# A change to a kernel

A Trainium2 kernel in raw Bass. Each change is traced through the code before it is run; then its result is given, and at the end why.

## The inputs

From the reference program:

~~~python
D_MODEL = 2048
BATCH = 1
SEQ = 256
DEPTH = 1
D_INNER_A = 3 * D_MODEL // 2
HEAD_DIM_A = 64
N_HEADS_A = D_INNER_A // HEAD_DIM_A
N_GROUPS_A = 8
HEADS_PER_GROUP = N_HEADS_A // N_GROUPS_A
D_STATE_A = 128
CONV_A = 4
CHUNK = 256
CONV_DIM_A = D_INNER_A + 2 * N_GROUPS_A * D_STATE_A
D_S5 = D_MODEL // 2
S5_GROUP = 16
N_GROUPS_S5 = D_S5 // S5_GROUP
S5_STATE = 64
D_FF = 256 * ((8 * D_MODEL // 3 + 255) // 256)
CONV_FFN = 3
EPS = 1e-6
DT_MIN = 1e-3
DT_MAX = 1e-1
EIG_MAX = -1e-4
IN_COLS = D_INNER_A + CONV_DIM_A + N_HEADS_A + D_S5 + 2 * D_MODEL
kernel_name = "hybrid_ssd_s5_gated_convffn"
~~~

The reference program's inputs, by name, type and shape:

~~~text
x: float32 [1, 256, 2048]
norm_mix_w: float32 [1, 2048]
w_in: float32 [1, 2048, 13360]
conv_a_w: float32 [1, 4, 5120]
conv_a_b: float32 [1, 5120]
dt_bias: float32 [1, 48]
a_log: float32 [1, 48]
d_a: float32 [1, 48]
norm_a_w: float32 [1, 3072]
w_proj_a: float32 [1, 3072, 2048]
s5_lam_re: float32 [1, 64, 64]
s5_lam_im: float32 [1, 64, 64]
s5_log_dt: float32 [1, 64]
s5_b_re: float32 [1, 64, 64, 16]
s5_b_im: float32 [1, 64, 64, 16]
s5_c_re: float32 [1, 64, 16, 64]
s5_c_im: float32 [1, 64, 16, 64]
s5_d: float32 [1, 1024]
w_s5_glu: float32 [1, 1024, 4096]
w_out: float32 [1, 2048, 2048]
norm_ffn_w: float32 [1, 2048]
w_up: float32 [1, 2048, 11264]
conv_ffn_w: float32 [1, 3, 11264]
conv_ffn_b: float32 [1, 11264]
w_down: float32 [1, 5632, 2048]
norm_final_w: float32 [2048]
~~~

## The kernel

This version passes the check below. Parts that the changes do not touch are left out, as marked.

~~~python
import math
from contextlib import ExitStack
import numpy as np
import concourse.bass as bass
from concourse import mybir
F32, F32R, I32 = mybir.dt.float32, mybir.dt.float32r, mybir.dt.int32
ALU, ACTF = mybir.AluOpType, mybir.ActivationFunctionType
ds = bass.ds
P = 128
L = 256
D_MODEL, D_INNER, D_S5, D_FF = 2048, 3072, 1024, 5632
HEADS, GROUPS = 48, 8
HPG = HEADS // GROUPS
HALF = HPG // 2
TPG = D_INNER // GROUPS // P
EPS, EIG_MAX = 1e-6, -1e-4
KT = D_MODEL // P
# ... lines 18 to 20 left out
ML = L + P
PHASES = {"dt": (1, 4, 1), "u": (4, 4, 2), "zx": (24, 4, 4), "bc": (8, 4, 4), "gate": (16, 4, 2),
# ... lines 23 to 37 left out
class Tally:
    def __init__(self, eng, sem):
        self.eng, self.sem, self.n, self.i, self.per, self.start = eng, sem, 0, None, 0, 0
    def enter(self, i, per, first=0):
        self.i, self.per, self.first, self.start = i, per, first, self.n
# ... lines 43 to 45 left out
    def begun(self, ins):
        ins.then_inc(self.sem, 1)
        self.n += 1
    def hold(self, but=0):
        n = self.n - but
        self.eng.wait_ge(self.sem, n if self.i is None else self.i * self.per + (n - self.first * self.per))
    def done(self, ins):
        self.begun(ins)
        self.hold()
def build_program(nc, a, out):
    ctx = ExitStack()
    with ctx:
        base = nc.sbuf_base + -nc.sbuf_base % 64
        room = nc.sbuf_usable_end - base
        K = 1024
# ... lines 61 to 67 left out
        act16 = at("act16", [P, KT, 2 * L], F32R, 48 * K)
        zx = at("zx", [P, 24, 2, L], F32, 80 * K)
# ... lines 70 to 73 left out
        gates = at("gates", [P, 32, L], F32, 128 * K)
# ... lines 75 to 96 left out
        W = 176 * K
        dec = [at(f"dec{k}", [P, HALF, ML], F32, W + k * 4608) for k in range(2)]
        xst = at("xst", [P, TPG, L], F32, W + 9216)
        xtok = at("xtok", [P, 2, HPG * 64], F32, W + 12288)
        cbm = at("cbm", [P, ML], F32, W + 15360)
        mask = at("mask", [P, ML], F32, W + 16896)
        mask_in = at("mask_in", [P, ML], F32, W + 18432)
        ident = at("ident", [P, P], F32, W + 19968)
        dtt = at("dtt", [P, 2, HEADS], F32, W + 20480)
# ... lines 106 to 121 left out
        psum = ctx.enter_context(nc.psum_tensor("psum", [P, 8, 512], F32))
        BU = [psum[:, b, :].rearrange("p (c n) -> p c n", c=2) for b in (4, 6)]
        YS5 = psum[:, 5, 0:L]
        CB, XP = psum[:, 4, 0:ML], [psum[:, 5, 0:ML], psum[:, 6, 0:ML]]
        YY = [psum[:, 7, 0:L], psum[:, 7, L:2 * L], psum[:, 4, 0:L]]
        NS = psum[:, 7, 0:L]
        DTT = psum[:, 5, 0:2 * HEADS].rearrange("p (s h) -> p s h", s=2)
        def sem(name):
            return ctx.enter_context(nc.semaphore(name))
        x_in, w_in, b_in = [[sem(f"{n}{k}") for k in range(4)] for n in ("x_in", "w_in", "b_in")]
        parm_in, s5_in, h_in, out_done, scr_w = map(sem, ("parm_in", "s5_in", "h_in", "out_done", "scr_w"))
        dec_in = [sem("dec_in0"), sem("dec_in1")]
        hi_ready, lo_ready, unit_used, hsum_ready, sum_ready = map(
            sem, ("hi_ready", "lo_ready", "unit_used", "hsum_ready", "sum_ready"))
        dve_step, act_step, pool_step, const_ready = map(sem, ("dve_step", "act_step", "pool_step", "const_ready"))
        xsq_used, xw_ready, xwhi_ready, xwlo_ready, hw_ready, hwhi_ready, hwlo_ready = map(
            sem, ("xsq_used", "xw_ready", "xwhi_ready", "xwlo_ready", "hw_ready", "hwhi_ready", "hwlo_ready"))
        xsq_ready, sq_ready, sqacc_ready, ns_ready, rs_ready, v_ready, vhi_ready, vlo_ready = map(
            sem, ("xsq_ready", "sq_ready", "sqacc_ready", "ns_ready", "rs_ready", "v_ready", "vhi_ready", "vlo_ready"))
        dtp_in, dt_in, dt_exp, dt_row, dt_T, dt_v = map(sem, ("dtp_in", "dt_in", "dt_exp", "dt_row", "dt_T", "dt_v"))
        s5_square, s5_inv, s5p_ready, u_ready, iota_ready, angm_ready = map(
            sem, ("s5_square", "s5_inv", "s5p_ready", "u_ready", "iota_ready", "angm_ready"))
        th_ready, sincos, bu_ready, ang_ready, tab_ready, x5_ready, y5_ready, cz_ready, y5_out, y5_gelu, y5_hi, y5_lo = map(
            sem, ("th_ready", "sincos", "bu_ready", "ang_ready", "tab_ready", "x5_ready", "y5_ready", "cz_ready",
                  "y5_out", "y5_gelu", "y5_hi", "y5_lo"))
        tap_ready = sem("tap_ready")
# ... lines 148 to 155 stand in the diff
        block = ctx.enter_context(nc.Block())
        def col(name, n):
            return parm[:, ds(n + PARM[name], 1)]
        def sums(g, half):
            b = 2 * (g % 2)
            return psum[:, b:b + 2, half * L:half * L + L]
        @block.sync
        def _(sp):
            for c in range(4):
                sp.dma_start(xin[:, 4 * c:4 * c + 4, :], a["x"][:, 4 * c:4 * c + 4, :]).then_inc(x_in[c], 16)
                if c == 0:
                    sp.dma_start(parm[:, :], a["parm"]).then_inc(parm_in, 16)
            for n in range(RING):
                sp.dma_start(raw[:, n, :], a["w_dt"][n]).then_inc(w_in[n], 16)
            sp.dma_start(dtp[0:HEADS, 0:2], a["dtp"]).then_inc(dtp_in, 16)
            sp.dma_start(s5in[:, :, :], a["s5_lam"]).then_inc(s5_in, 16)
            sp.dma_start(craw[:, :, :, :], a["s5_c"]).then_inc(s5_in, 16)
            for name in list(PHASES)[1:]:
                groups, quads, per = PHASES[name]
                with sp.Fori(0, groups // per) as i:
                    for j in range(per * quads):
                        n = UNIT0[name] + j
                        sp.wait_ge(lo_ready, i * (per * quads) + (n - RING + 1))
                        sp.dma_start(raw[:, n % RING, :],
# ... lines 180 to 186 left out
        def _(pool):
# ... lines 188 to 190 left out
            step.done(nc.gpsimd.memset(bz[:, :, :, :], 0.0))
# ... lines 192 to 196 left out
            def load_decay(g, half):
                rows = scr[ds(g * HPG + half * HALF, HALF), :]
                for lo, off in ((0, 0), (P, L)):
                    pool.dma_start(dec[half][:, :, off:off + L - lo],
                                   rows[:, lo:L].rearrange("(o h) n -> o h n", o=1).to_broadcast([P, HALF, L - lo])
# ... lines 202 to 207 left out
            step.done(nc.gpsimd.memset(ident[:, :], 0.0))
            nc.gpsimd.affine_select(out=ident[:, :], in_=ident[:, :], compare_op=ALU.not_equal, fill=1.0, base=0,
                                    pattern=[[-1, P]], channel_multiplier=1).then_inc(const_ready, 1)
            for m, keep in ((mask, ALU.is_gt), (mask_in, ALU.is_ge)):
                step.done(nc.gpsimd.memset(m[:, :], 1.0))
# ... lines 213 to 216 left out
            def both(to, x, c, y, op0, op1):
                step.done(G.tensor_scalar(s5p[:, 20, :], x, c, None, op0))
                step.done(G.tensor_tensor(to, s5p[:, 20, :], y, op1))
            def horner(to, x, coefs):
                step.done(G.tensor_scalar(to, x, coefs[0], None, ALU.mult))
                for c in coefs[1:]:
                    both(to, to, c, x, ALU.add, ALU.mult)
            def mul(to, x, y, op=ALU.mult):
                step.done(G.tensor_tensor(to, x, y, op))
# ... lines 226 to 230 left out
            step.done(G.tensor_scalar(s[0], s5in[:, 0, :], EIG_MAX, None, ALU.min))
            mul(s[14], s[0], s[0])
            mul(s[15], lam_im, lam_im)
            G.tensor_tensor(s[14], s[14], s[15], ALU.add).then_inc(s5_square, 1)
            step.done(G.tensor_scalar(s[1], s5in[:, 2, :], -87.0, 88.0, ALU.max, ALU.min))
            step.done(G.tensor_scalar(s[2], s[1], LOG2E, MAGIC, ALU.mult, ALU.add))
            step.done(G.tensor_scalar(s[2], s[2], MAGIC, None, ALU.subtract))
            both(s[1], s[2], -LN2_HI, s[1], ALU.mult, ALU.add)
            both(s[1], s[2], -LN2_LO, s[1], ALU.mult, ALU.add)
            horner(s[3], s[1], [1.0 / math.factorial(k) for k in range(7, 0, -1)])
            step.done(G.tensor_scalar(s5i[:, :], s[2], 127.0, 8388608.0, ALU.add, ALU.mult))
            both(s[4], s[3], 1.0, s5i[:, :].bitcast(F32), ALU.add, ALU.mult)
            mul(s[6], lam_im, s[4])
            step.done(G.tensor_scalar(s[6], s[6], 1.0 / (2 * math.pi), None, ALU.mult))
            step.done(G.tensor_scalar(s[7], s[6], MAGIC, None, ALU.add))
            step.done(G.tensor_scalar(s[7], s[7], MAGIC, None, ALU.subtract))
            mul(s[6], s[6], s[7], ALU.subtract)
            G.tensor_scalar(angle, s[6], 0.5, -0.5, ALU.min, ALU.max).then_inc(th_ready, 1)
            mul(s[5], s[0], s[4])
            step.done(G.tensor_scalar(s[5], s[5], -88.0, 1.0 / 256, ALU.max, ALU.mult))
            horner(s[8], s[5], [1.0 / math.factorial(k) for k in range(6, 0, -1)])
            for _ in range(8):
                both(s[8], s[8], 2.0, s[8], ALU.add, ALU.mult)
            step.done(G.tensor_scalar(modulus, s[8], 1.0, None, ALU.add))
            pool.wait_ge(sincos, 2)
            both(s[11], s[10], 2.0, s[10], ALU.mult, ALU.mult)
            mul(s[12], modulus, s[11])
            mul(s[12], s[8], s[12], ALU.subtract)
            mul(s[13], modulus, s[9])
            pool.wait_ge(s5_inv, 1)
            mul(s[16], s[12], s[0])
            mul(s[17], s[13], lam_im)
            mul(s[16], s[16], s[17], ALU.add)
            mul(s[16], s[16], s[15])
            mul(s[18], s[13], s[0])
            mul(s[19], s[12], lam_im)
            mul(s[18], s[18], s[19], ALU.subtract)
            mul(s[18], s[18], s[15])
            def wide(k):
                return s5p[:, k:k + 1, :].rearrange("p o j -> p j o").to_broadcast([P, S5T, 16])
            cr, ci, t0, t1 = craw[:, 0], craw[:, 1], ctmp[:, 0], ctmp[:, 1]
            mul(t0, cr, wide(16))
            mul(t1, ci, wide(18))
            mul(cfold[:, 0], t0, t1, ALU.subtract)
            mul(t0, cr, wide(18))
            mul(t1, ci, wide(16))
            step.done(G.tensor_scalar(t0, t0, -1.0, None, ALU.mult))
# ... lines 278 to 294 left out
            for n in range(2):
# ... lines 296 to 298 left out
                with pool.Fori(0, 8 - n) as i:
                    pool.wait_ge(sqacc_ready, i + (9 * n + 1))
                    pool.wait_ge(sq_ready, i + (8 * n + 1))
                    nc.gpsimd.tensor_tensor(sqacc[:, :, :], sqacc[:, :, :], sq[:, :, :],
                                            ALU.add).then_inc(sqacc_ready, 1)
        @block.scalar
        def _(act):
            step = Tally(act, act_step)
            fn = nc.scalar.activation
            def split_hi(n, ahead=0):
# ... lines 309 to 312 left out
                fn(whi[:, s, :], raw[:, s, :], ACTF.Copy).then_inc(hi_ready, 1)
            def take_hsum(g, end, gi=0, ui=0):
# ... lines 315 to 318 left out
                fn(hsum[:, tiles, :], sums(g, 1)[:, tiles, :], ACTF.Copy).then_inc(hsum_ready, 1)
            def root(count, to):
                step.done(fn(rs[:, :], NS, ACTF.Ln, bias=EPS, scale=1.0 / count))
                fn(rs[:, :], rs[:, :], ACTF.Exp, scale=-0.5).then_inc(to, 1)
# ... lines 323 to 325 left out
            def squares(c):
# ... lines 327 to 329 left out
                fn(xsq[:, c % 2], xin[:, 4 * c:4 * c + 4, :], ACTF.Square).then_inc(xsq_ready, 1)
            def weighed_hi(c):
                act.wait_ge(xw_ready, c + 1)
                fn(nw[:, 4 * c:4 * c + 4, 0:L], xin[:, 4 * c:4 * c + 4, :], ACTF.Copy).then_inc(xwhi_ready, 1)
# ... lines 334 to 349 left out
            def group_hsum(name, i, r):
                _, per, quads, u0, g0 = phase(name)
                take_hsum(g0 + r, u0 + (r + 1) * quads, i * per, i * (per * quads))
            def normed_hi(c):
                act.wait_ge(v_ready, c + 1)
                fn(act16[:, 4 * c:4 * c + 4, 0:L], xin[:, 4 * c:4 * c + 4, :], ACTF.Copy).then_inc(vhi_ready, 1)
            for r in range(4):
                for j in range(4):
                    split_hi(UNIT0["u"] + r * 4 + j + RING)
                    if r == 0 and j == 0:
                        act.wait_ge(dtp_in, 16)
                        fn(dtp[0:HEADS, 2:3], dtp[0:HEADS, 1:2], ACTF.Exp).then_inc(dt_exp, 1)
                        act.wait_ge(dt_in, 1)
                        fn(dtw[0:HEADS, 2, :], dtw[0:HEADS, 1, :], ACTF.Exp).then_inc(dt_exp, 1)
                    if r == 0 and j == 3:
                        act.wait_ge(th_ready, 1)
                        fn(s5p[:, 9, :], s5k[:, 0, :], ACTF.Sin, scale=TWO_PI).then_inc(sincos, 1)
                        fn(s5p[:, 10, :], s5k[:, 0, :], ACTF.Sin, scale=TWO_PI / 2).then_inc(sincos, 1)
# ... lines 368 to 373 left out
            def angles(tile):
                f = s5k[:, 0, ds(tile, 1)]
                step.begun(fn(ang[:, 0, :], iota[:, :], ACTF.Identity, scale=f))
                step.done(fn(ang[:, 1, :], iota[:, :], ACTF.Identity, scale=f, bias=0.25))
                fn(angm[:, :, :], ang[:, :, :], ACTF.Identity, bias=MAGIC).then_inc(angm_ready, 1)
            def sines(k, count):
                act.wait_ge(ang_ready, count)
                fn(tab[k][:, :, :], ang[:, :, :], ACTF.Sin, scale=-TWO_PI).then_inc(tab_ready, 1)
            def group_tap(name, i, r):
                _, per, quads, u0, g0 = phase(name)
                if name == "u" or name == "zx" and r % 2 == 0:
                    return
                act.wait_ge(sum_ready, i * per + (g0 + r + 1))
                act.nop(nofuse=True)
                for t in range(2):
                    if name == "zx":
                        to, q = zx[:, ds(i * 4 + (r - 1 + t), 1), 1, :], i * 4 + (r - 1 + t)
                    else:
                        to, q = bc[:, ds(i * 4 + r, 1), t, :], i * 8 + (24 + 2 * r + t)
                    ins = fn(to.rearrange("p o n -> p (o n)"), cpad[:, t, 3:3 + L], ACTF.Identity,
                             scale=col("conv_a_w", q * 4 + 3), bias=col("conv_a_b", q))
                ins.then_inc(tap_ready, 1)
            def group_silu(name, i, r):
                _, per, quads, u0, g0 = phase(name)
                if name == "u":
                    return
                if name == "zx" and r % 2 == 0:
                    act.wait_ge(sum_ready, i * per + (g0 + r + 1))
                    to = zx[:, ds(i * 4 + r, 2), 0, :]
                    fn(to, to, ACTF.Silu).then_inc(z_done, 1)
                elif name == "zx":
                    act.wait_ge(conv_done, i * 2 + (r // 2 + 1))
                    act.nop(nofuse=True)
                    to = zx[:, ds(i * 4 + (r - 1), 2), 1, :]
                    fn(to, to, ACTF.Silu).then_inc(xbc_done, 1)
                else:
                    act.wait_ge(conv_done, i * per + (12 + r + 1))
                    to = bc[:, ds(i * 4 + r, 1), :, :].rearrange("p o c n -> p (o c) n")
                    fn(to, to, ACTF.Silu).then_inc(xbc_done, 1)
            def mixer_turn(name, i, blk, prev):
                _, per, quads, u0, g0 = phase(name)
                start = prev[0] == "u"
                for r in range(per):
                    def hi(j):
                        split_hi(u0 + r * quads + j + RING, i * (per * quads))
# ... lines 419 to 421 left out
                    hi(0)
# ... lines 423 to 425 left out
                    hi(1)
# ... lines 427 to 430 left out
                    hi(2)
                    group_silu(*before)
                    hi(3)
# ... lines 434 to 436 left out
            mixer_turn("zx", 0, 0, ("u", 0, 3))
            with act.Fori(1, 6) as i:
                step.enter(i, 8, 1)
                mixer_turn("zx", i, i, ("zx", i - 1, 3))
                step.leave(6)
            mixer_turn("bc", 0, 6, ("zx", 5, 3))
            mixer_turn("bc", 1, 7, ("bc", 0, 3))
            def group_root(g):
                act.wait_ge(yns_ready, g + 1)
                root(TPG * P, yrs_ready)
            def group_hi(g):
                act.wait_ge(yv_ready, g + 1)
                fn(y_hl[:, ds(g * TPG, TPG), 0:L], zx[:, ds(g * TPG, TPG), 1, :], ACTF.Copy).then_inc(yhi_ready, 1)
            def gate_turn(i, prev):
                _, per, quads, u0, g0 = phase("gate")
                def hi(j):
                    split_hi(u0 + j + RING, i * 8)
                def decay(half):
                    act.wait_ge(scan_ready, i * 2 + (half + 1))
                    fn(dec[half][:, :, :], dec[half][:, :, :], ACTF.Exp).then_inc(exp_ready, 1)
                def stage():
                    fn(bst[:, :], bc[:, ds(i, 1), 0, :].rearrange("p o n -> p (o n)"), ACTF.Copy).then_inc(staged, 1)
                    fn(xst[:, :, :], zx[:, ds(i * TPG, TPG), 1, :], ACTF.Copy).then_inc(staged, 1)
                if prev is None:
                    group_hsum("bc", 1, 3)
                    hi(0)
                    group_tap("bc", 1, 3)
                    act.wait_ge(x5_ready, 32)
                    act.wait_ge(y5_ready, 31)
                    act.wait_ge(xbc_done, 16)
                    stage()
                    hi(1)
                    hi(2)
                    group_silu("bc", 1, 3)
                    act.wait_ge(xbc_done, 20)
# ... lines 472 to 495 stand in the diff
                step.enter(i, 1, 1)
                gate_turn(i, i - 1)
                step.leave(GROUPS)
            def proj_turn(i):
                _, per, quads, u0, g0 = phase("proj")
                start = isinstance(i, int)
                for r in range(per):
                    for j in range(quads):
                        split_hi(u0 + r * quads + j + RING, i * (per * quads))
                        if start and r == 0 and j == 0:
                            group_root(GROUPS - 1)
                        if start and r == 0 and j == 2:
                            group_hi(GROUPS - 1)
                        if j == 3:
                            if start and r == 0:
                                act.wait_ge(sum_ready, GROUP0["proj"])
                            to = gates[:, ds(i * 4 + 2 * r, 2), :]
                            fn(to, to, ACTF.Sigmoid).then_inc(ga_sig, 1)
                    if start and r == 1:
                        fn(ub[:, :, :], ub[:, :, :], ACTF.Gelu_apprx_tanh).then_inc(y5_gelu, 1)
                    take_hsum(g0 + r, u0 + (r + 1) * quads, i * per, i * (per * quads))
                    if start and r == 1:
                        act.wait_ge(y5_gelu, 1)
                        act.wait_ge(ylo_ready, 8)
                        fn(yb_hl[:, :, 0:L], ub[:, :, :], ACTF.Copy).then_inc(y5_hi, 1)
# ... lines 521 to 523 left out
            def glu_sigmoid(g):
                act.wait_ge(sum_ready, g + (GROUP0["glu"] + 1))
                fn(tsum[:, 1, :], tsum[:, 1, :], ACTF.Sigmoid).then_inc(glu_sig, 1)
            def merged_hi(g):
                act.wait_ge(m_sum, g + 1)
                fn(act16[:, ds(g, 1), 0:L], gates[:, ds(g, 1), :], ACTF.Copy).then_inc(m_hi, 1)
            def glu_turn(i, r, prev):
                _, per, quads, u0, g0 = phase("glu")
                to = gates[:, ds(i * 2 + (16 + r), 1), :]
                fn(to, to, ACTF.Sigmoid).then_inc(gb_sig, 1)
                split_hi(u0 + r * 2 + RING, i * 4)
                if prev is not None:
                    glu_sigmoid(prev)
                split_hi(u0 + r * 2 + 1 + RING, i * 4)
                if prev is not None:
                    merged_hi(prev)
                take_hsum(g0 + r, u0 + (r + 1) * 2, i * 2, i * 4)
# ... lines 541 to 547 left out
            def weighed_h_hi(g):
                act.wait_ge(hw_ready, g + 1)
                act.nop(nofuse=True)
                fn(nw[:, ds(g * 2, 2), 0:L], hw[:, :, :], ACTF.Copy).then_inc(hwhi_ready, 1)
            def residual_phase(name, n, i, r, prev=None, last=False):
                groups, quads, per = PHASES[name]
                u0, g0 = UNIT0[name], GROUP0[name]
                for j in range(quads):
                    if not (last and r == per - 1 and j >= quads - RING):
                        split_hi(u0 + r * quads + j + RING, i * (per * quads))
                    if prev is not None and j == 1:
                        weighed_h_hi(prev)
                take_hsum(g0 + r, u0 + (r + 1) * quads, i * per, i * (per * quads))
                act.wait_ge(sum_ready, i * per + (g0 + r + 1))
                act.wait_ge(sqacc_ready, i * per + (9 * n + r + 1))
                fn(sq[:, :, :], h[:, ds(i * (2 * per) + 2 * r, 2), :], ACTF.Square).then_inc(sq_ready, 1)
# ... lines 564 to 569 left out
            def ff_silu(g):
                act.wait_ge(conv2_done, g + 1)
                fn(tsum[:, 0, :], tsum[:, 0, :], ACTF.Silu).then_inc(silu2_done, 1)
            def ff_hi(g, skip=0):
                act.wait_ge(f_sum, g + 1)
                fn(ff[:, ds(g + skip, 1), 0:L], tsum[:, 0:1, :], ACTF.Copy).then_inc(f_hi, 1)
            def up_turn(i, r, prev, skip=0):
                _, per, quads, u0, g0 = phase("up")
                for j in range(4):
                    split_hi(u0 + r * 4 + j + RING, i * 8)
                    if prev is not None and j == 0:
                        ff_silu(prev)
                    if prev is not None and j == 2:
                        ff_hi(prev, skip)
                    if prev is None and j == 2:
                        act.wait_ge(ns_ready, 2)
                        root(D_MODEL, rs_ready)
                take_hsum(g0 + r, u0 + (r + 1) * 4, i * 2, i * 8)
# ... lines 588 to 605 left out
        def _(dve):
# ... lines 607 to 612 left out
            def add_halves(to, g, gi=0):
                dve.wait_ge(hsum_ready, gi + (g + 1))
                tiles = slice(0, 2 if g else 1)
                V.tensor_tensor(to, sums(g, 0)[:, tiles, :], hsum[:, tiles, :], ALU.add).then_inc(sum_ready, 1)
            def wide_rs(n):
                return rs[:, :].rearrange("p (o n) -> p o n", o=1).to_broadcast([P, n, L])
            def horner(to, x, coefs):
                step.done(V.tensor_scalar(to, x, coefs[0], None, ALU.mult))
                for c in coefs[1:]:
                    step.done(V.scalar_tensor_tensor(to, to, c, x, ALU.add, ALU.mult))
            def mul(to, x, y, op=ALU.mult):
                step.done(V.tensor_tensor(to, x, y, op))
# ... lines 625 to 647 left out
            add_halves(tsum[:, 0:1, :], 0)
            d = [dtw[0:HEADS, k, :] for k in range(7)]
            def dt_inputs():
                dve.wait_ge(sum_ready, 1)
                dve.wait_ge(rs_ready, 1)
                mul(tsum[:, 0, :], tsum[:, 0, :], rs[:, :])
                dve.wait_ge(dtp_in, 16)
                step.done(V.tensor_scalar(d[0], tsum[0:HEADS, 0, :], dtp[0:HEADS, 0:1], None, ALU.add))
                V.scalar_tensor_tensor(d[1], d[0], -1.0, d[0], ALU.mult, ALU.min).then_inc(dt_in, 1)
            def dt_quotient():
                dve.wait_ge(dt_exp, 2)
                step.done(V.tensor_scalar(d[3], d[2], 2.0, None, ALU.add))
                step.done(V.reciprocal(d[3], d[3]))
                mul(d[3], d[3], d[2])
                mul(d[4], d[3], d[3])
            def dt_series():
                horner(d[5], d[4], [1.0 / k for k in (13, 11, 9, 7, 5, 3)])
            def dt_rows():
                step.done(V.scalar_tensor_tensor(d[5], d[5], 1.0, d[3], ALU.add, ALU.mult))
                step.done(V.tensor_scalar(d[0], d[0], 0.0, None, ALU.max))
                step.done(V.scalar_tensor_tensor(d[6], d[5], 2.0, d[0], ALU.mult, ALU.add))
# ... lines 669 to 672 left out
            def normed_lo(c):
                dve.wait_ge(vhi_ready, c + 1)
                k = slice(4 * c, 4 * c + 4)
                V.tensor_tensor(act16[:, k, L:2 * L], xin[:, k, :], act16[:, k, 0:L], ALU.subtract).then_inc(vlo_ready, 1)
            def u_sums(r):
                add_halves(ub[:, 2 * r:2 * r + 2, :], GROUP0["u"] + r)
# ... lines 679 to 682 left out
            def lo(j):
                split_lo(UNIT0["u"] + j + RING)
            lo(0)
            dt_inputs()
            lo(1)
            dt_quotient()
            lo(2)
            dt_series()
            lo(3)
            dt_rows()
            lo(4)
            u_sums(0)
            normed(0)
            lo(5)
            u_scaled(0)
            lo(6)
            normed_lo(0)
            lo(7)
            dve.wait_ge(s5_square, 1)
            V.reciprocal(s5p[:, 15, :], s5p[:, 14, :]).then_inc(s5_inv, 1)
            lo(8)
            u_sums(1)
            normed(1)
            lo(9)
            u_scaled(1)
            lo(10)
            normed_lo(1)
            lo(11)
            normed(2)
            lo(12)
            u_sums(2)
            normed(3)
            lo(13)
            u_scaled(2)
            normed_lo(2)
            lo(14)
            lo(15)
# ... lines 720 to 723 left out
            sin2, cos2 = [[tab[b][:, k:k + 1, :].to_broadcast([P, 2, L]) for b in range(2)] for k in range(2)]
# ... lines 725 to 735 left out
            def s5_inputs(r, count, first):
# ... lines 737 to 739 left out
                step.begun(V.tensor_tensor(st[r % 2][:, 0, :], rot1[:, 0, :], rot2[:, 1, :], ALU.add))
                step.begun(V.tensor_tensor(st[r % 2][:, 1, :], rot1[:, 1, :], rot2[:, 0, :], ALU.subtract))
            def s5_scan(r, tile):
                step.hold()
                m = s5k[:, 1, ds(tile, 1)].to_broadcast([P, L])
                for k in range(2):
                    step.begun(V.tensor_tensor_scan(rot1[:, k, :], m, st[r % 2][:, k, :], 0.0, ALU.mult, ALU.add))
# ... lines 747 to 750 left out
            def s5_states(r):
                step.hold()
                V.tensor_tensor(st[r % 2][:, 0, :], rot2[:, 0, :], rot3[:, 1, :], ALU.subtract)
                V.tensor_tensor(st[r % 2][:, 1, :], rot2[:, 1, :], rot3[:, 0, :], ALU.add).then_inc(x5_ready, 1)
            def conv_pair(to, tile, taps, w, b, ready, tap_done=False):
                for k in range(taps - (2 if tap_done else 1), -1, -1):
                    off = 3 - (taps - 1) + k
                    for t in range(2):
                        src, q = cpad[:, t, off:off + L], tile + t
                        if k == taps - 1:
                            ins = V.tensor_scalar(to[t], src, col(w, q * taps + k), col(b, q), ALU.mult, ALU.add)
                        else:
                            if not (tap_done and k == taps - 2):
                                step.hold(but=1)
                            ins = V.scalar_tensor_tensor(to[t], src, col(w, q * taps + k), to[t], ALU.mult, ALU.add)
# ... lines 766 to 768 left out
            def s5_out(blk):
                dve.wait_ge(y5_ready, blk * 4 + 4)
                to = ub[:, ds(blk, 1), :].rearrange("p o n -> p (o n)")
                V.scalar_tensor_tensor(to, to, col("s5_d", blk), YS5, ALU.mult, ALU.add).then_inc(y5_out, 1)
            def group_sums(name, i, r):
                _, per, quads, u0, g0 = phase(name)
                if name == "u":
                    u_sums(3)
                elif name == "zx" and r % 2 == 0:
                    add_halves(zx[:, ds(i * 4 + r, 2), 0, :], g0 + r, i * per)
                else:
                    add_halves(cpad[:, :, 3:3 + L], g0 + r, i * per)
            def group_conv(name, i, r):
                _, per, quads, u0, g0 = phase(name)
                if name == "u":
                    u_scaled(3)
                if name == "u" or name == "zx" and r % 2 == 0:
                    return
                if name == "zx":
# ... lines 788 to 790 left out
                if name == "zx":
                    to = [zx[:, ds(i * 4 + (r - 1 + t), 1), 1, :].rearrange("p o n -> p (o n)") for t in range(2)]
# ... lines 793 to 796 left out
            def cpad_free(name, i, r):
                if name == "bc":
                    dve.wait_ge(conv_done, i * 4 + (12 + r + 1))
                elif name == "zx" and r % 2:
                    dve.wait_ge(conv_done, i * 2 + (r // 2 + 1))
            def mixer_turn(name, i, blk, prev):
                _, per, quads, u0, g0 = phase(name)
                start = prev[0] == "u"
                for r in range(per):
                    def lo(j):
                        split_lo(u0 + r * quads + j + RING, i * (per * quads))
# ... lines 808 to 810 left out
                    lo(0)
# ... lines 812 to 814 left out
                    lo(1)
                    group_conv(*before)
                    if r == 0 and start:
                        dve.wait_ge(dt_T, 1)
                        V.tensor_copy(dtt[:, :, :], DTT).then_inc(dt_v, 1)
                    s5_scan(r, tile)
                    lo(2)
# ... lines 822 to 834 left out
                    lo(3)
            s5_fractions(1)
            dve.wait_ge(s5p_ready, 1)
            mixer_turn("zx", 0, 0, ("u", 0, 3))
            with dve.Fori(1, 6) as i:
                step.enter(i, 4 * 8 + 2 * 5, 1)
                mixer_turn("zx", i, i, ("zx", i - 1, 3))
                step.leave(6)
            mixer_turn("bc", 0, 6, ("zx", 5, 3))
            mixer_turn("bc", 1, 7, ("bc", 0, 3))
            def group_norm(g):
                dve.wait_ge(yrs_ready, g + 1)
                for k in range(TPG):
                    x = zx[:, ds(g * TPG + k, 1), 1, :].rearrange("p o n -> p (o n)")
                    ins = V.scalar_tensor_tensor(x, x, col("norm_a", g * TPG + k), rs[:, :], ALU.mult, ALU.mult)
                ins.then_inc(yv_ready, 1)
            def group_lo(g):
                q = ds(g * TPG, TPG)
                dve.wait_ge(yhi_ready, g + 1)
                V.tensor_tensor(y_hl[:, q, L:2 * L], zx[:, q, 1, :], y_hl[:, q, 0:L],
                                ALU.subtract).then_inc(ylo_ready, 1)
            def gate_turn(i, prev):
                _, per, quads, u0, g0 = phase("gate")
                def lo(j):
                    split_lo(u0 + j + RING, i * 8)
                def scan(half):
                    dve.wait_ge(dec_in[half], i * 32 + 32)
                    for k in range(HALF):
                        ins = V.tensor_tensor_scan(dec[half][:, k, :], dec[half][:, k, :], mask[:, :], 0.0,
                                                   ALU.add, ALU.mult)
                    ins.then_inc(scan_ready, 1)
                def blocks(half):
                    dve.wait_ge(exp_ready, i * 2 + (half + 1))
# ... lines 868 to 909 stand in the diff
                dve.wait_ge(y_ready, i * 2 + 2)
                for k in range(TPG):
                    x = zx[:, ds(i * TPG + k, 1), 1, :].rearrange("p o n -> p (o n)")
                    ins = V.scalar_tensor_tensor(x, x, col("d_a", i * TPG + k), YY[k], ALU.mult, ALU.add)
# ... lines 914 to 924 stand in the diff
                _, per, quads, u0, g0 = phase("proj")
                start = isinstance(i, int)
                for r in range(per):
                    for j in range(quads):
                        split_lo(u0 + r * quads + j + RING, i * (per * quads))
                        if start and r == 0 and j == 0:
                            group_norm(GROUPS - 1)
                        if start and r == 0 and j == 2:
                            group_lo(GROUPS - 1)
                    add_halves(tsum[:, :, :], g0 + r, i * per)
                    dve.wait_ge(sum_ready, i * per + (g0 + r + 1))
                    dve.wait_ge(ga_sig, i * per + (r + 1))
                    to = gates[:, ds(i * 4 + 2 * r, 2), :]
                    mul(to, tsum[:, :, :], to)
            proj_turn(0)
            dve.wait_ge(y5_hi, 1)
            V.tensor_tensor(yb_hl[:, :, L:2 * L], ub[:, :, :], yb_hl[:, :, 0:L], ALU.subtract).then_inc(y5_lo, 1)
            with dve.Fori(1, 4) as i:
                step.enter(i, 2, 1)
                proj_turn(i)
                step.leave(4)
            def merge(g):
                gb, ga = gates[:, ds(g + 16, 1), :], gates[:, ds(g, 1), :]
                dve.wait_ge(glu_sig, g + 1)
                mul(tsum[:, 0, :], tsum[:, 0, :], tsum[:, 1, :])
                mul(tsum[:, 0:1, :], tsum[:, 0:1, :], gb)
                V.tensor_tensor(ga, ga, tsum[:, 0:1, :], ALU.add).then_inc(m_sum, 1)
            def merged_lo(g):
                dve.wait_ge(m_hi, g + 1)
                to = act16[:, ds(g, 1), :]
                V.tensor_tensor(to[:, :, L:2 * L], gates[:, ds(g, 1), :], to[:, :, 0:L], ALU.subtract).then_inc(m_lo, 1)
            def glu_turn(i, r, prev):
                _, per, quads, u0, g0 = phase("glu")
                split_lo(u0 + r * 2 + RING, i * 4)
                if prev is not None:
                    merge(prev)
                split_lo(u0 + r * 2 + 1 + RING, i * 4)
                if prev is not None:
                    merged_lo(prev)
                add_halves(tsum[:, :, :], g0 + r, i * 2)
            glu_turn(0, 0, None)
            glu_turn(0, 1, 0)
            with dve.Fori(1, 8) as i:
                step.enter(i, 4, 1)
# ... lines 969 to 989 left out
            def residual_phase(name, i, r, prev=None, last=False):
                groups, quads, per = PHASES[name]
                u0, g0 = UNIT0[name], GROUP0[name]
                for j in range(quads):
                    if not (last and r == per - 1 and j >= quads - RING):
                        split_lo(u0 + r * quads + j + RING, i * (per * quads))
                    if prev is not None and j == 0:
# ... lines 997 to 1000 left out
                    if prev is not None and j == 2 and name == "out":
# ... lines 1002 to 1004 left out
                dve.wait_ge(hsum_ready, i * per + (g0 + r + 1))
                mul(hg, hg, hsum[:, :, :], ALU.add)
                V.tensor_tensor(hg, sums(g0 + r, 0), hg, ALU.add).then_inc(sum_ready, 1)
            residual_phase("out", 0, 0)
            residual_phase("out", 0, 1, 0)
            with dve.Fori(1, 4) as i:
                step.enter(i, 2, 1)
# ... lines 1012 to 1024 left out
            def up_turn(i, r, prev, skip=0):
                _, per, quads, u0, g0 = phase("up")
                for j in range(4):
                    split_lo(u0 + r * 4 + j + RING, i * 8)
                    if prev is not None and j == 1:
                        ff_product(prev)
                    if prev is not None and j == 3:
                        ff_lo(prev, skip)
                add_halves(cpad[:, :, 3:3 + L], g0 + r, i * 2)
                dve.wait_ge(sum_ready, i * 2 + (g0 + r + 1))
                dve.wait_ge(rs_ready, 2)
                mul(cpad[:, :, 3:3 + L], cpad[:, :, 3:3 + L], wide_rs(2))
# ... lines 1037 to 1039 left out
            with dve.Fori(1, 8) as i:
                step.enter(i, 12, 1)
# ... lines 1042 to 1046 left out
            with dve.Fori(9, 22) as i:
                step.enter(i, 12, 9)
# ... lines 1049 to 1063 left out
        def _(pe):
            mm = nc.tensor.matmul
            def unit(name, r, q, act, i=0):
                groups, quads, per = PHASES[name]
                n, g = UNIT0[name] + r * quads + q, GROUP0[name] + r
                pe.wait_ge(lo_ready, i * (per * quads) + (n + 1))
                if q == 0 and g + (i * per if isinstance(i, int) else 0) >= 2:
                    pe.wait_ge(sum_ready, i * per + (g - 1))
                s, b = n % RING, 2 * (g % 2)
                for k in range(4):
                    row = 4 * q + k
                    x = act[:, row + (KT if name == "down" and row >= KT else 0), :]
                    first, last = q == 0 and k == 0, q == quads - 1 and k == 3
                    tiles = range(1 if name == "dt" else 2)
                    def cols(t):
                        return slice(k * L + t * P, k * L + t * P + P)
                    for t in tiles:
                        mm(psum[:, b + t, :], whi[:, s, cols(t)], x, start=first, stop=False)
                    for t in tiles:
                        ins = mm(psum[:, b + t, L:2 * L], wlo[:, s, cols(t)], x[:, 0:L], start=False, stop=last)
                ins.then_inc(unit_used, 1)
            def ones_sum(parts):
                for k, x in enumerate(parts):
                    ins = mm(NS, ones[:, :], x, start=k == 0, stop=k == len(parts) - 1)
                return ins
# ... lines 1089 to 1096 left out
            for q in range(4):
                pe.wait_ge(xwlo_ready, q + 1)
                unit("dt", 0, q, nw)
            for i in range(2):
                for r in range(2):
                    for q in range(4):
                        unit("u", r, q, nw, i)
# ... lines 1104 to 1114 left out
            def mixer_turn(name, i, blk, prev):
                for r in range(4):
                    pe.wait_ge(b_in[r], blk * 32 + 32)
                    for k in range(2):
                        ins = mm(BU[r % 2][:, k, :], bz[:, r, k, :],
                                 ub[:, ds(blk, 1), :].rearrange("p o n -> p (o n)"), start=True, stop=True)
                    ins.then_inc(bu_ready, 1)
                    for q in range(3):
                        if prev is None and r == 0:
                            pe.wait_ge(vlo_ready, q + 1)
                        unit(name, r, q, act16, i)
                    if r:
                        if r == 1 and prev is None:
                            pe.wait_ge(dt_v, 1)
                        if r == 1:
                            pe.wait_ge(cz_ready, blk + 1)
                        s5_product(r - 1, blk * 4 + (r - 1))
                    elif prev is not None:
                        s5_product(3, prev * 4 + 3)
                    if prev is None and r == 0:
                        pe.wait_ge(vlo_ready, 4)
                    unit(name, r, 3, act16, i)
            mixer_turn("zx", 0, 0, None)
            pe.wait_ge(u_ready, 4)
            with pe.Fori(1, 6) as i:
                mixer_turn("zx", i, i, i - 1)
# ... lines 1141 to 1149 stand in the diff
                    for k in range(HALF):
                        hd = half * HALF + k
                        y = YY[hd // 2][64 * (hd % 2):64 * (hd % 2) + 64]
                        x = slice(64 * hd, 64 * hd + 64)
                        mm(y, xtok[:, 0, x], dec[half][:, k, 0:L], start=True, stop=False)
                        ins = mm(y[:, P:L], xtok[:, 1, x], dec[half][:, k, L:ML], start=False, stop=True)
                    ins.then_inc(y_ready, 1)
                unit("gate", 0, 0, act16, i)
                if prev is not None:
                    unit("gate", 0, 1, act16, i)
                    group_squares(prev)
                else:
                    unit("gate", 0, 1, act16, i)
                    unit("gate", 0, 2, act16, i)
                    s5_product(3, 31)
                    unit("gate", 0, 3, act16, i)
                    pe.wait_ge(y5_out, 8)
                pe.wait_ge(staged, i * 2 + 2)
                c = bc[:, ds(i, 1), 1, :].rearrange("p o n -> p (o n)")
                mm(CB[:, 0:L], bst[:, 0:P], c, start=True, stop=True)
                mm(CB[:, L:ML], bst[:, P:L], c[:, P:L], start=True, stop=True).then_inc(cb_ready, 1)
                for k in range(2):
                    for t in range(TPG):
                        ins = nc.tensor.transpose(XP[k][:, t * P:t * P + P], xst[:, t, k * P:k * P + P], ident[:, :])
                ins.then_inc(xp_ready, 1)
                if prev is not None:
                    unit("gate", 0, 2, act16, i)
                    unit("gate", 0, 3, act16, i)
# ... lines 1178 to 1188 stand in the diff
                gate_turn(i, i - 1)
            def plain_turn(name, i, src, ready=None, need=None):
                groups, quads, per = PHASES[name]
                for r in range(per):
                    for q in range(quads):
                        if ready is not None and r == 0:
                            pe.wait_ge(ready, need(q))
                        unit(name, r, q, src, i)
                        if name == "proj" and ready is not None and r == 0 and q == 0:
                            group_squares(GROUPS - 1)
                        if name == "up" and ready is not None and r == 0 and q == 2:
                            pe.wait_ge(sqacc_ready, 9)
                            ones_sum([sqacc[:, k, :] for k in range(2)]).then_inc(ns_ready, 1)
            for name, src, ready, need in (("proj", y_hl, ylo_ready, lambda q: (4 * q + 3) // TPG + 1),
                                           ("glu", yb_hl, y5_lo, lambda q: 1),
                                           ("out", act16, m_lo, lambda q: 4 * q + 4),
                                           ("up", nw, hwlo_ready, lambda q: 2 * q + 2),
                                           ("down", ff, f_lo, lambda q: 4 * q + 4)):
                groups, quads, per = PHASES[name]
                plain_turn(name, 0, src, ready, need)
                with pe.Fori(1, groups // per) as i:
                    plain_turn(name, i, src)
            pe.wait_ge(sqacc_ready, 17)
            for k in range(4):
# ... lines 1213 to 1229 left out
def kernel(**inputs):
# ... lines 1231 to 1235 left out
    z, x, b, c, dt, u, gate = (w_in[:, cut[k]:cut[k + 1]] for k in range(7))
# ... lines 1237 to 1243 left out
    a = {
        "x": np.ascontiguousarray(v["x"][0].reshape(L, KT, P).transpose(2, 1, 0)),
        "w_dt": _units(w_in[:, cut[4]:cut[4] + 256]), "w_u": _units(u), "w_zx": _units(_pairs(z, x, 256)),
        "w_bc": _units(_pairs(b, c)), "w_gate": _units(gate), "w_proj": _units(v["w_proj_a"][0]),
# ... lines 1248 to 1269 left out
~~~

## The check

Each version is built for the chip and then run in the instruction-level simulator with its race detector on. The run must end, and the outputs must be finite and agree with the reference within bounds. A version can fail by a data race, a semaphore race, a deadlock, NaN or inf, wrong values, a read of memory that it has not written, or a refusal by the build. The simulator fills memory that was never written with NaN and refuses most reads of bytes that still belong to an earlier tile.

## Change 1, to the kernel above

~~~diff
--- before.py
+++ after.py
@@ -148,8 +148,8 @@
         z_done, conv_done, xbc_done, staged, cb_ready, xp_ready, scan_ready, exp_ready, m_ready, y_ready = map(
             sem, ("z_done", "conv_done", "xbc_done", "staged", "cb_ready", "xp_ready", "scan_ready", "exp_ready",
                   "m_ready", "y_ready"))
-        yz_ready, ysq_ready, yns_ready, yrs_ready, yv_ready, yhi_ready, ylo_ready = map(
-            sem, ("yz_ready", "ysq_ready", "yns_ready", "yrs_ready", "yv_ready", "yhi_ready", "ylo_ready"))
+        ysum_ready, yz_ready, ysq_ready, yns_ready, yrs_ready, yv_ready, yhi_ready, ylo_ready = map(
+            sem, ("ysum_ready", "yz_ready", "ysq_ready", "yns_ready", "yrs_ready", "yv_ready", "yhi_ready", "ylo_ready"))
         ga_sig, gb_sig, glu_sig, m_sum, m_hi, m_lo, conv2_done, silu2_done, f_sum, f_hi, f_lo = map(
             sem, ("ga_sig", "gb_sig", "glu_sig", "m_sum", "m_hi", "m_lo", "conv2_done", "silu2_done", "f_sum",
                   "f_hi", "f_lo"))
@@ -472,24 +472,25 @@
                     act.wait_ge(z_done, 12)
                     decay(0)
                     hi(3)
+                    decay(1)
                 else:
                     stage()
                     hi(0)
+                    decay(0)
                     hi(1)
+                    decay(1)
                     group_root(prev)
-                    decay(0)
                     hi(2)
                     hi(3)
-                decay(1)
                 take_hsum(g0, u0 + 4, i * 2, i * 8)
-                hi(4)
                 if prev is not None:
                     group_hi(prev)
+                hi(4)
                 hi(5)
+                act.wait_ge(yz_ready, i + 1)
+                fn(zx[:, ds(i * TPG, TPG), 0, :], zx[:, ds(i * TPG, TPG), 1, :], ACTF.Square).then_inc(ysq_ready, 1)
                 hi(6)
                 hi(7)
-                act.wait_ge(yz_ready, i + 1)
-                fn(zx[:, ds(i * TPG, TPG), 0, :], zx[:, ds(i * TPG, TPG), 1, :], ACTF.Square).then_inc(ysq_ready, 1)
                 take_hsum(g0 + 1, u0 + 8, i * 2, i * 8)
             gate_turn(0, None)
             with act.Fori(1, GROUPS) as i:
@@ -868,42 +869,46 @@
                     V.tensor_tensor(dec[half][:, :, :], dec[half][:, :, :],
                                     cbm[:, :].rearrange("p (o n) -> p o n", o=1).to_broadcast([P, HALF, ML]),
                                     ALU.mult).then_inc(m_ready, 1)
-                lo(0)
+                def tokens():
+                    dve.wait_ge(cb_ready, i + 1)
+                    V.tensor_tensor(cbm[:, :], CB, mask_in[:, :], ALU.mult)
+                    dve.wait_ge(xp_ready, i + 1)
+                    for k in range(2):
+                        ins = V.tensor_tensor(
+                            xtok[:, k, :].rearrange("p (h n) -> p h n", h=HPG),
+                            XP[k].rearrange("p (h n) -> p h n", h=HPG),
+                            dtt[:, k, ds(i * HPG, HPG)].rearrange("p (h o) -> p h o", o=1).to_broadcast([P, HPG, 64]),
+                            ALU.mult)
+                    step.done(ins)
                 if prev is None:
+                    lo(0)
                     group_sums("bc", 1, 3)
                     scan(0)
                     s5_out(7)
                     group_conv("bc", 1, 3)
-                else:
-                    scan(0)
-                lo(1)
-                if prev is None:
+                    lo(1)
                     lo(2)
                     scan(1)
                     lo(3)
-                dve.wait_ge(cb_ready, i + 1)
-                V.tensor_tensor(cbm[:, :], CB, mask_in[:, :], ALU.mult)
-                dve.wait_ge(xp_ready, i + 1)
-                for k in range(2):
-                    ins = V.tensor_tensor(
-                        xtok[:, k, :].rearrange("p (h n) -> p h n", h=HPG), XP[k].rearrange("p (h n) -> p h n", h=HPG),
-                        dtt[:, k, ds(i * HPG, HPG)].rearrange("p (h o) -> p h o", o=1).to_broadcast([P, HPG, 64]),
-                        ALU.mult)
-                step.done(ins)
-                if prev is not None:
+                    tokens()
+                    blocks(0)
+                    add_halves(gates[:, ds(i * 4, 2), :], g0, i * 2)
+                    blocks(1)
+                else:
+                    scan(0)
+                    lo(0)
+                    scan(1)
+                    tokens()
+                    blocks(0)
+                    lo(1)
+                    blocks(1)
                     lo(2)
-                    scan(1)
-                blocks(0)
-                if prev is not None:
                     group_norm(prev)
+                    add_halves(gates[:, ds(i * 4, 2), :], g0, i * 2)
                     lo(3)
-                add_halves(gates[:, ds(i * 4, 2), :], g0, i * 2)
-                blocks(1)
+                    group_lo(prev)
                 lo(4)
                 lo(5)
-                if prev is not None:
-                    group_lo(prev)
-                lo(6)
                 if prev is None:
                     dve.wait_ge(xbc_done, 20)
                     dve.wait_ge(z_done, 12)
@@ -914,11 +919,16 @@
                 step.done(ins)
                 q = ds(i * TPG, TPG)
                 V.tensor_tensor(zx[:, q, 1, :], zx[:, q, 1, :], zx[:, q, 0, :], ALU.mult).then_inc(yz_ready, 1)
+                lo(6)
+                dve.wait_ge(ysq_ready, i + 1)
+                t = [zx[:, ds(i * TPG + k, 1), 0, :].rearrange("p o n -> p (o n)") for k in range(TPG)]
+                mul(t[0], t[0], t[1], ALU.add)
+                V.tensor_tensor(t[0], t[0], t[2], ALU.add).then_inc(ysum_ready, 1)
                 lo(7)
                 add_halves(gates[:, ds(i * 4 + 2, 2), :], g0 + 1, i * 2)
             gate_turn(0, None)
             with dve.Fori(1, GROUPS) as i:
-                step.enter(i, 2, 1)
+                step.enter(i, 3, 1)
                 gate_turn(i, i - 1)
                 step.leave(GROUPS)
             def proj_turn(i):
@@ -1141,9 +1151,8 @@
             with pe.Fori(0, 2) as i:
                 mixer_turn("bc", i, i + 6, i + 5)
             def group_squares(g):
-                pe.wait_ge(ysq_ready, g + 1)
-                ones_sum([zx[:, ds(g * TPG + t, 1), 0, :].rearrange("p o n -> p (o n)")
-                          for t in range(TPG)]).then_inc(yns_ready, 1)
+                pe.wait_ge(ysum_ready, g + 1)
+                ones_sum([zx[:, ds(g * TPG, 1), 0, :].rearrange("p o n -> p (o n)")]).then_inc(yns_ready, 1)
             def gate_turn(i, prev):
                 def heads(half):
                     pe.wait_ge(m_ready, i * 2 + (half + 1))
@@ -1178,11 +1187,13 @@
                 unit("gate", 1, 0, act16, i)
                 if prev is None:
                     unit("gate", 1, 1, act16, i)
+                if prev is not None:
+                    pe.wait_ge(yrs_ready, i)
                 heads(0)
-                unit("gate", 1, 2 if prev is None else 1, act16, i)
                 heads(1)
                 if prev is not None:
-                    unit("gate", 1, 2, act16, i)
+                    unit("gate", 1, 1, act16, i)
+                unit("gate", 1, 2, act16, i)
                 unit("gate", 1, 3, act16, i)
             gate_turn(0, None)
             with pe.Fori(1, GROUPS) as i:
~~~

### Trace

1. Hunks in order.
   - Semaphores: `ysum_ready` is added.
   - ACT `gate_turn`: `decay(0)` and `decay(1)` move before `group_root(prev)`, `group_hi(prev)` before `hi(4)`, and the `Square` before `hi(6)`.
   - DVE: the CB/XP work becomes `tokens()`, and scans, blocks, `group_norm`, `add_halves(g0)`, `group_lo` and `lo` are reordered. `lo(6)` moves after `yz_ready`, and two adds over `zx[...,0,:]` are new.
   - DVE loop: `step.enter(i, 2, 1)` becomes `(i, 3, 1)`.
   - PE `group_squares`: it waits `ysum_ready` and issues one matmul into NS (bank 7).
   - PE `gate_turn`: it gains a wait on `yrs_ready`, and heads(0) and heads(1) run before unit(1,1), or before unit(1,2) in turn 0.

2. New name. `ysum_ready` is made by the same `map(sem, ...)`, with eight names on each side. The printed declarations come to roughly a hundred semaphores, below the 256 on the core, of which some are reserved. It has one incrementer, the second add, once per turn, so it reads i+1 after turn i. The wait is `g + 1`: 1 in turn 1 (g=0), 7 in turn 7, and 8 in proj for g=7. The counts match.

3. Tally. In a DVE turn `step.done` is called in `tokens()`, after the y loop, and in `mul(t[0], ...)`, which makes 3. Let the count after turn 0 be N. At i=1 the first hold is 1*3 + (N+1-3) = N+1. At i=2 it is 6 + N+1-3 = N+4, and at i=7 it is 21 + N+1-3 = N+19, after 18 increments in turns 1 to 6. These are exact. ACT still makes one step per looped turn, in `root`, so its `enter(i, 1, 1)` still fits.

4. Data of the new adds. DVE writes `zx[q,1]` and increments `yz_ready`. ACT waits `yz_ready, i + 1` and overwrites `zx[...,0]` with the square, so DVE's read of the old channel 0 has finished. DVE waits `ysq_ready, i + 1`, then t0 += t1. The hold inside `step.done` closes the read-after-write before t0 += t2. PE waits `ysum_ready` and reads tile g*TPG only. Before, NS was ones times each of three tiles, accumulated. Now it is ones times their sum, the same value up to fp32 rounding. The single matmul has start and stop both true (k=0, len 1), so no stale partial enters.

5. Bank 7 is shared by NS and YY[0]/YY[1]. Can `group_squares(prev)` overwrite YY before DVE reads it? YY is read before `step.done(ins)` and `yz_ready`, and `ysum_ready` follows both, so that side is ordered. Can heads(0) overwrite NS, or touch bank 7, while ACT's `Ln` reads it? `Ln` is held before `Exp`, `Exp` increments `yrs_ready`, and PE now does `pe.wait_ge(yrs_ready, i)`. At i=1 the count is 1 after `group_root(0)`, and at i=7 it is 7. DVE returns to bank 7 only at `y_ready, i * 2 + 2`, after heads(1). The PSUM page of the Trainium skill makes any two engines on one bank and quadrant an error even at different columns, and these waits keep the engines apart.

6. Banks 4, 5 and 6. CB (bank 4) is written after `staged, i * 2 + 2`. ACT reaches `stage()` of turn i after the previous turn's `yz_ready` wait, hence after DVE read YY[2]. DVE reads CB and XP in `tokens()`, whose `step.done` precedes both blocks. heads(1) writes YY[2] only after `m_ready` 2i+2. The new adjacency of heads(0) and heads(1) stays on PE, and heads(1) still waits for its own m. Within a head the start matmul and its accumulating partner are adjacent, so the bits cleared by the next head's start belong to finished sums.

7. Deadlock, middle turn. The bodies of `split_hi` and `split_lo` are left out. The call index u0+j+RING and the slot n % RING imply that hi(j) needs unit j of this turn used, lo(j) needs hi(j), and unit 4+j needs lo(j).
   - PE: u0, u1, squares(prev), CB/XP, u2, u3, u4, yrs, heads(0), heads(1), u5, u6, u7.
   - ACT: stage, hi0, decay0, hi1, decay1, root, hi2, hi3, hsum, group_hi, hi4, hi5, Square, hi6, hi7, hsum.
   - DVE: scan0, lo0, scan1, tokens, blocks0, lo1, blocks1, lo2, norm, add, lo3, group_lo, lo4, lo5, y, yz, lo6, ysq adds, lo7, add.

8. Edges of that turn.
   - u0 to u3 use lo4 to lo7 of the previous turn, and squares(prev) uses that turn's `ysum_ready`. CB/XP need only stage.
   - decay1 needs scan1, which DVE reaches after lo0, and lo0 needs hi0 and u0.
   - root needs NS, which precedes any wait on yrs. Could PE's yrs wait starve root through hi2? It cannot, since root stands before hi2 on ACT.
   - norm needs yrs, and `group_hi` needs yv from norm. The take_hsum before it needs u3; norm does not need hsum.
   - hi4 needs u4, which needs lo0. hi5 needs u5, which follows heads(1) and both blocks; blocks1 is before lo5 on DVE. u5 uses lo1.
   - `y_ready` needs heads(1), already fed. Square needs yz, and hi6 needs u6 and lo2. DVE waits in lo6 for hi6 and then for ysq, both reachable. hi7 needs u7 and lo3.
   No cycle appears.

9. Turn 0. DVE runs lo0, bc sums, scan0, s5_out(7), conv, lo1, lo2, scan1, lo3, tokens, blocks0, add, blocks1. ACT runs decay0, hi3, decay1, hsum. lo3 needs hi3, which needs decay0 and u3; u3 follows `s5_product(3, 31)`. The `y5_out, 8` wait before CB is fed by s5_out(7), before lo1. add needs hsum after decay1, whose scan1 is earlier. PE reaches u5 before heads, then heads(1), u6, u7. heads(1) needs blocks1, which needs no later unit. Turn 0 skips the yrs wait, and squares do not run there, so NS holds nothing live.

10. Reused SBUF. For scan(1) moved earlier, `dec_in[half], i * 32 + 32` still guards the load; the pool side of `load_decay` is left out. `xtok` is rewritten in turn i after `y_ready` of turn i-1, by which point heads had read it. `rs` is rewritten by root(prev) after ACT passed `yv_ready` for prev-1 in group_hi. `bst` and `xst` are rewritten after the previous yz, beyond the PE reads. group_hi(prev) follows yv, yrs and yns, so any overlay of y_hl on channel 0 would be written after PE's NS read; the placement is not printed.

11. Sum banks. `add_halves(g0)` moves after blocks1 but keeps its `hsum_ready` wait. The following unit("gate",0,0) keeps `sum_ready, i * per + (g - 1)`, met by that add. The order of sum_ready increments is still g0, then g0+1.

12. Tail. `group_squares(7)` after proj unit 0 waits for `ysum_ready` 8, from turn 7. Root, norm, hi and lo for group 7 are unchanged, and ylo need(5)=8 is met as before. The new tensor_tensor operands are fp32 in SBUF on all partitions and legal.

13. Weighing. No fault is found. The riskiest access is heads(0) writing bank 7 after NS, closed by `pe.wait_ge(yrs_ready, i)`. Next is the in-place square sum, closed by the `ysq_ready` wait and the hold. The remaining risk lies in the unprinted pool and split lines. The forecast is a pass.

Verdict before the run: it passes the check (chance of passing: 88 in 100).

### Result

The version passed the check. It also gave the right result on a Trainium2 chip.

## Why change 1 passed

A near version failed with a data race:

~~~text
PsumBankConflict: PSUM bank conflict (core 0): PE WRITE(psum) and the earlier Activation READ(psum) both use PSUM bank 7, partitions 0-31, and nothing orders them: the earlier instruction is Activation instruction #429 and engine PE is only synchronized with Activation instructions through #426.
Prior Instruction I-2660 : ACT Activation wait:S[yns_ready]>=R[Activation_Activation___fori_2610_i_snap_2613] out=[dt.float32@rs_100_set:[[256, 128], [1, 256]]] in=[dt.float32@psum_set+3584:[[4096, 128], [1, 256]], 0.000001, 0.0026041666666666665, 0] func=ActivationFunctionType.Ln  update:S[act_step]++1
[cut]
~~~

From that version to this one:

~~~diff
--- before.py
+++ after.py
@@ -1188,4 +1188,6 @@
                 if prev is None:
                     unit("gate", 1, 1, act16, i)
+                if prev is not None:
+                    pe.wait_ge(yrs_ready, i)
                 heads(0)
                 heads(1)
~~~

The weak spot is bank 7. `NS` and `YY[0]` are both `psum[:, 7, 0:L]`: ACT's `Ln` in `root` reads it, and `heads(0)` then writes it.

In the kernel before the change, ACT ran `group_root(prev)` and then `decay(0)`. `heads(0)` waits `m_ready`, which `blocks(0)` raises only after `exp_ready` from that decay, so the chain also covered the held `Ln`. The change puts both decays ahead of `group_root(prev)`, and `m_ready` no longer says anything about `Ln`. The new `pe.wait_ge(yrs_ready, i)` restores the order: `Ln` is held by `step.done`, and the following `Exp` raises `yrs_ready`, which is 1 at i=1 and 7 at i=7.

The near version lacks exactly that wait. Its message shows the `Ln` waiting on `yns_ready` and reading `psum_set+3584`, that is 7*512, bank 7 column 0. PE is ordered with Activation only through #426, while the read is #429. The printed part of the message does not name the PE instruction. The wait that removes the fault stands directly before `heads(0)`, whose three heads all write `YY[0]` or `YY[1]` in bank 7, so the write is likely the first matmul there. The case rests on the bank rule, stated by the message and by the PSUM page of the Trainium skill, together with the order of the code.

The trace in hindsight. The forecast was right. Step 5 decided it: it asked whether `heads(0)` could touch bank 7 during `Ln` and closed the question with `pe.wait_ge(yrs_ready, i)`, the very line whose absence fails in the near version. It did not say that the old order of `decay(0)` after the root had given this protection. Step 11 is loose: `add_halves(g0)` moves after `blocks(1)` only in turns 1 to 7, while in turn 0 it stays between the two blocks, as step 9 lists it. Recounted: the holds N+1, N+4 and N+19, `ysum_ready` 1, 7 and 8, and need(5)=8. Step 7 inferred the split waits, and step 10 left the pool side of `load_decay` and the `y_hl` placement open; the pass shows no fault there in the simulator, and the chip run gave the right result.

To carry over. When work is moved ahead of a PSUM read on one engine, check whether a later writer of that bank was ordered with the read only through the moved work's semaphore; if so, look for a direct wait on a semaphore raised after the read.
